# A change to a kernel

A Trainium2 kernel in raw Bass. Each change is traced through the code before it is run; then its result is given, and at the end why.

## The inputs

From the reference program:

~~~python
D_MODEL = 2048
BATCH = 1
SEQ = 256
DEPTH = 2
DEC_BATCH = 8
DEC_SEQ = 8
PAST_LEN = 2048
PAGE_SIZE = 128
N_A_LAYERS = DEPTH // 2
N_B_LAYERS = DEPTH - N_A_LAYERS
CONV_A_WIDTH = 31
FFN_CONV_WIDTH = 3
D_FF = ((8 * D_MODEL // 3 + 255) // 256) * 256
HEAD_DIM = 64
N_HEADS = D_MODEL // HEAD_DIM
N_KV_HEADS = max(1, N_HEADS // 8)
GROUP = N_HEADS // N_KV_HEADS
WINDOW = 128
BLOCK = WINDOW
DN_ALPHA = (2.0 * DEPTH) ** 0.25
DN_BETA = (8.0 * DEPTH) ** -0.25
LN_EPS = 1e-5
NEG_BIG = -1e30
kernel_name = 'yoco_conformer_swa_sink_decoder_step'
_drawn_inputs = setup_inputs
def setup_inputs(seed: int = 0) -> dict:
    key = jax.random.key(seed)
    ks = jax.random.split(key, 32)
    nrm = lambda k, shape, scale: jax.random.normal(k, shape, dtype=jnp.float32) * scale
    D, F, KVW = D_MODEL, D_FF, N_KV_HEADS * HEAD_DIM
    return {
        'x_prompt': nrm(ks[0], (BATCH, SEQ, D), 1.0),
        'x_sample': nrm(ks[1], (DEC_BATCH, DEC_SEQ, D), 1.0),
        'state_conv_a': nrm(ks[2], (N_A_LAYERS, DEC_BATCH, CONV_A_WIDTH - 1, D), 0.5),
        'state_ffn_conv': nrm(ks[3], (DEPTH, DEC_BATCH, FFN_CONV_WIDTH - 1, F), 1.0),
        'cache_k_win': nrm(ks[4], (DEC_BATCH, WINDOW, N_KV_HEADS, HEAD_DIM), 1.0),
        'cache_v_win': nrm(ks[5], (DEC_BATCH, WINDOW, N_KV_HEADS, HEAD_DIM), 1.0),
        'a_w_in': nrm(ks[6], (N_A_LAYERS, D, 2 * D), D ** -0.5),
        'a_b_in': nrm(ks[7], (N_A_LAYERS, 2 * D), 0.02),
        'a_w_dw': nrm(ks[8], (N_A_LAYERS, CONV_A_WIDTH, D), CONV_A_WIDTH ** -0.5),
        'a_b_dw': nrm(ks[9], (N_A_LAYERS, D), 0.02),
        'a_norm_g': 1.0 + nrm(ks[10], (N_A_LAYERS, D), 0.02),
        'a_norm_b': nrm(ks[11], (N_A_LAYERS, D), 0.02),
        'a_w_out': nrm(ks[12], (N_A_LAYERS, D, D), D ** -0.5 * DN_BETA),
        'a_b_out': nrm(ks[13], (N_A_LAYERS, D), 0.02),
        'w_kv': nrm(ks[14], (D, 2 * KVW), D ** -0.5),
        'b_w_q': nrm(ks[15], (N_B_LAYERS, D, N_HEADS * HEAD_DIM), D ** -0.5),
        'b_sinks': nrm(ks[16], (N_B_LAYERS, N_HEADS), 0.5),
        'b_w_o': nrm(ks[17], (N_B_LAYERS, N_HEADS * HEAD_DIM, D), (N_HEADS * HEAD_DIM) ** -0.5 * DN_BETA),
        'f_w_up': nrm(ks[18], (DEPTH, D, 2 * F), D ** -0.5),
        'f_w_dw': nrm(ks[19], (DEPTH, FFN_CONV_WIDTH, F), FFN_CONV_WIDTH ** -0.5),
        'f_b_dw': nrm(ks[20], (DEPTH, F), 0.02),
        'f_w_down': nrm(ks[21], (DEPTH, F, D), F ** -0.5 * DN_BETA),
        'ln_mix_g': 1.0 + nrm(ks[22], (DEPTH, D), 0.02),
        'ln_mix_b': nrm(ks[23], (DEPTH, D), 0.02),
        'ln_ffn_g': 1.0 + nrm(ks[24], (DEPTH, D), 0.02),
        'ln_ffn_b': nrm(ks[25], (DEPTH, D), 0.02),
    }
def setup_inputs(seed=0):
    import zlib
    import numpy as np
    out = dict(_drawn_inputs(seed))
    spreads = {}
    factors = {'a_b_dw': 5.772,
     'a_norm_g': 8.0,
     'a_norm_b': 8.0,
     'a_b_out': 3.623,
     'b_sinks': 4.59,
     'f_b_dw': 8.0}
    for name, (base, spread) in spreads.items():
        noise = np.random.default_rng([zlib.crc32(name.encode()), seed]).standard_normal(out[name].shape)
        drawn = base * np.exp(spread * noise) if base else spread * noise
        out[name] = __import__('jax').numpy.asarray(drawn.astype(out[name].dtype))
    for name, factor in factors.items():
        out[name] = (out[name] * factor).astype(out[name].dtype)
    return out
~~~

## The kernel

This version passes the check below. Parts that the changes do not touch are left out, as marked.

~~~python
from contextlib import ExitStack, nullcontext
from collections import namedtuple
import numpy as np
import concourse.bass as bass
from concourse import mybir
F32 = mybir.dt.float32
F32R = mybir.dt.float32r
ALU = mybir.AluOpType
ACT = mybir.ActivationFunctionType
AXX = mybir.AxisListType.X
P = 128
D = 2048
KD = D // P
SEQ = 256
NB, NQ = 8, 8
NS = NB * NQ
T = SEQ + NS
# ... lines 18 to 20 left out
LAYERS = 2
CW = 31
HIST = CW - 1
FW = 3
SEG = 8
NSEG = T // SEG
PSEG = SEQ // SEG
SEGW = HIST + SEG
HD = 64
NH = 32
WINDOW = 128
SKEYS = WINDOW + NQ
ALPHA = float((2.0 * LAYERS) ** 0.25)
EPS = 1e-5
QSCALE = float(HD ** -0.5)
# ... lines 36 to 40 left out
MASKED = 1e35
TX = T + 2
DEFERRED = 7
# ... lines 44 to 46 left out
GQ = KD // 2
UNITS = 2
ROUNDS = 2 * NB // UNITS
Phase = namedtuple("Phase", "name base groups kt")
def phases():
    out, base = {}, 0
    order = [("w_in", 2 * KD, 8), ("w_out", KD, 8)]
    for l in range(LAYERS):
        if l == 1:
            order += [("w_kv", 4, 8), ("w_q", KD, 8), ("w_o0", KD, 4), ("w_o1", KD, 4)]
        for h in range(2):
            order += [(f"up{l}{h}", 2 * HALF, 8), (f"down{l}{h}", KD, HALF // 2)]
    for name, groups, kt in order:
        out[name] = Phase(name, base, groups, kt)
        base += groups
    return out
PARAMS = [("b_in", (2 * KD, 1)), ("w_dw", (KD, CW)), ("b_dw", (KD, 1)), ("norm_g", (KD, 1)), ("norm_b", (KD, 1)),
          ("b_out", (KD, 1)), ("f_w_dw", (LAYERS * KF, FW)), ("f_b_dw", (LAYERS * KF, 1)),
# ... lines 65 to 71 stand in the diff
        n = int(np.prod(shape))
        out[name] = (at, n, shape)
        at += n
    return out, at
def trunk_kernel(nc, io):
    ph = phases()
    pcols, n_params = columns(PARAMS)
    ccols, n_consts = columns(CONSTS)
    with ExitStack() as ctx:
        def sb(name, shape, dt=F32):
            return ctx.enter_context(nc.sbuf_tensor(name, shape, dt))
        def sem(name):
            return ctx.enter_context(nc.semaphore(name))
        def bank(name):
# ... lines 86 to 99 left out
        probs_t = rows4[:, :, :].rearrange("p a b -> p (a b)")[:, 0:6 * P]
        ffn_in = sb("ffn_in", [P, KF, NB, FW - 1])
        ffn_out = sb("ffn_out", [P, KF, NB + 1, FW - 1])
        gate_s = sb("gate_s", [P, NB, FW - 1 + NQ])
        with nc.sbuf_tensor("conv_y", [P, KD, T], F32) as conv_y, \
                nc.sbuf_tensor("u_pad", [P, HIST + T], F32) as u_pad, \
                nc.sbuf_tensor("u_seg", [P, NSEG, SEGW], F32) as u_seg, \
                nc.sbuf_tensor("hist", [P, KD, NB, HIST], F32) as hist, \
# ... lines 108 to 114 stand in the diff
                nc.sbuf_tensor("qo", [P, KD, T], F32) as qo, \
                nc.sbuf_tensor("q_st", [P, 2, SEQ], F32) as q_st, \
                nc.sbuf_tensor("q_s", [P, 2, NB, 8, NQ], F32) as q_s, \
                nc.sbuf_tensor("probs", [P, 2, 3, P], F32) as probs, \
                nc.sbuf_tensor("smx", [P, 6, 6], F32) as smx, \
                nc.sbuf_tensor("mrow", [P, T], F32) as mrow:
            pass
        with nc.sbuf_tensor("behind_h", [P, DEFERRED, 2, T], F32R), \
                nc.sbuf_tensor("ux", [P, 2, KD, TX], F32R) as ux:
# ... lines 124 to 128 left out
        acc = [bank("acc0"), bank("acc1")]
        sc = [bank("sc0"), bank("sc1")]
        pt = [bank("pt0"), bank("pt1")]
        ot = bank("ot")
        st = bank("st")
# ... lines 134 to 136 left out
        def const(name):
            a, n, shape = ccols[name]
            v = consts[:, a:a + n]
            return v.rearrange("p (i t) -> p i t", t=shape[1]) if len(shape) == 2 else v
        ident, ones_mean, ones_tile = const("ident"), const("ones_mean"), const("ones_tile")
        v_t = work[:, :, :]
        probs_s = [ffn_out[:, :, :, :].rearrange("p a b c -> p (a b c)")[:, b * UNITS * SKEYS:(b + 1) * UNITS * SKEYS]
                   .rearrange("p (u k) -> p u k", u=UNITS) for b in range(2)]
        work_flat = work[:, :, :].rearrange("p a b -> p (a b)")
        s_probs_t, s_probs_tn = work_flat[:, 0:UNITS * P], work_flat[:, UNITS * P:2 * UNITS * P]
# ... lines 147 to 151 left out
        raw_loaded = [sem(f"raw_loaded{s}") for s in range(4)]
        hi_ready, lo_ready = sem("hi_ready"), sem("lo_ready")
        multiplied = sem("multiplied")
        bank_read = [sem("bank_read0"), sem("bank_read1")]
        x_loaded = [sem(f"x_loaded{b}") for b in range(NBT)]
        tables_loaded = sem("tables_loaded")
        rhs_hi_ready, rhs_ready = sem("rhs_hi_ready"), sem("rhs_ready")
        zero_ready = sem("zero_ready")
        hist_loaded, state_saved, useg_built = sem("hist_loaded"), sem("state_saved"), sem("useg_built")
        prod_ready, parts_joined = sem("prod_ready"), sem("parts_joined")
        products_summed, sum_taken = sem("products_summed"), sem("sum_taken")
        dve_taps, pool_taps, conv0_done = sem("dve_taps"), sem("pool_taps"), sem("conv0_done")
        shift_ready, shift_taken, shifted = sem("shift_ready"), sem("shift_taken"), sem("shifted")
        squared, square_added = sem("squared"), sem("square_added")
        sum_added, sq_added = sem("sum_added"), sem("sq_added")
        mean_taken = sem("mean_taken")
        mean_ready, mean_squared, moments_ready = sem("mean_ready"), sem("mean_squared"), sem("moments_ready")
        var_ready, std_ready, rstd_ready = sem("var_ready"), sem("std_ready"), sem("rstd_ready")
        centered, scaled, applied = sem("centered"), sem("scaled"), sem("applied")
        ffn_in_loaded, ffn_out_saved = sem("ffn_in_loaded"), sem("ffn_out_saved")
        gate_taken, taps_done, gelu_done = sem("gate_taken"), sem("taps_done"), sem("gelu_done")
# ... lines 173 to 178 stand in the diff
        s_scores_ready, s_scores_read, s_step = sem("s_scores_ready"), sem("s_scores_read"), sem("s_step")
        s_exp_done, s_turned, s_taken = sem("s_exp_done"), sem("s_turned"), sem("s_taken")
        s_out_ready, s_out_read = sem("s_out_ready"), sem("s_out_read")
        att_hi_ready, att_ready = sem("att_hi_ready"), sem("att_ready")
        last_applied, y_saved = sem("last_applied"), sem("y_saved")
        ux_hi_ready, ux_ready, rows_ready = sem("ux_hi_ready"), sem("ux_ready"), sem("rows_ready")
        fix_step, gate_fixed = sem("fix_step"), sem("gate_fixed")
        mid_fix, mid_scaled, mid_shifted, mid_applied = (sem(f"mid_{n}") for n in ("fix", "scaled", "shifted", "applied"))
        late_scaled, late_shifted = sem("late_scaled"), sem("late_shifted")
        late_applied, late_hi_ready, late_ready = sem("late_applied"), sem("late_hi_ready"), sem("late_ready")
# ... lines 189 to 195 left out
            return chunk(p, ip, par_, 0) + 2
        def bank_count(p, ip):
            return p.base // 2 + ip + 1
        RHS_X, RHS_CONV = 0, NBT
        ATT = [(slice(0, 2), slice(0, SEQ)), (slice(2, GQ), slice(0, SEQ)), (slice(0, GQ), slice(SEQ, T)),
               (slice(GQ, KD), slice(0, T))]
        def s_bank(h):
            return sc[0] if h > ROUNDS // 2 and h % 2 else st
        def s_units(h):
            a, first = h // (ROUNDS // 2), UNITS * (h % (ROUNDS // 2))
            return a, [first + u for u in range(UNITS)]
        def over_tiles(row, n):
            return bass.AP(row.tensor, row.offset, [row.ap[0], [0, n], [1, T]])
        order = list(ph.values())
        after = {a.name: b for a, b in zip(order, order[1:])}
        block = ctx.enter_context(nc.Block())
        @block.sync
        def _(sp):
            def load(p, ip, par_, wait=True, chunks=(0, 1)):
                for j in chunks:
# ... lines 216 to 219 left out
                    sp.dma_start(w_raw[:, slot, 0:n], io[p.name][2 * ip + par_, :, j * n:(j + 1) * n]
                                 ).then_inc(raw_loaded[slot], 16)
            for p in order:
                first = 0
                if p.base == 0:
                    def load_x(b):
                        lo, hi = BATCHES[b]
                        sp.dma_start(xr[:, lo:hi, :], io["x"][:, lo:hi, :]).then_inc(x_loaded[b], 16)
# ... lines 228 to 238 left out
                    sp.dma_start(params[:, :], io["params"]).then_inc(tables_loaded, 16)
                    sp.dma_start(consts[:, :], io["consts"]).then_inc(tables_loaded, 16)
                    sp.dma_start(hist[:, 0, :, :], io["conv_state"][:, 0]).then_inc(hist_loaded, 16)
                    load(p, 1, 1)
                    sp.dma_start(hist[:, 1:KD, :, :], io["conv_state"][:, 1:KD]).then_inc(hist_loaded, 16)
# ... lines 244 to 246 left out
            for lo, hi in BATCHES[2:]:
# ... lines 248 to 252 left out
                sp.dma_start(io["y"][:, lo:hi, :], xr[:, lo:hi, :]).then_inc(y_saved, 16)
            sp.wait_ge(y_saved, 16 * (NBT - 2))
        @block.gpsimd
        def _(pool):
            def conv_taps(i):
                for n in range(1, POOL_TAPS):
# ... lines 259 to 261 left out
                    pool.tensor_tensor(prods[:, n, :], prods[:, n, :], prods[:, n - 1, :], ALU.add
                                       ).then_inc(pool_taps, 1)
            conv_taps(0)
            pool.dma_start(ffn_in[:, :, :, :], io["ffn_state"][0]).then_inc(ffn_in_loaded, 16)
            pool.dma_start(io["kc_out"], io["k_cache"][:, NQ:WINDOW, :]).then_inc(kv_saved, 16)
            pool.dma_start(io["vc_out"], io["v_cache"][:, NQ:WINDOW, :]).then_inc(kv_saved, 16)
            with pool.Fori(1, KD - 1) as i:
                conv_taps(i)
            pool.wait_ge(h_ready, KF)
# ... lines 271 to 277 stand in the diff
            pool.dma_start(io["k_new"], k_t[:, :, :]).then_inc(kv_saved, 16)
            pool.dma_start(io["v_new"], v_t).then_inc(kv_saved, 16)
            pool.wait_ge(h_ready, 2 * KF)
            pool.dma_start(io["ffn_state_out"][1], ffn_out[:, :, :, :]).then_inc(ffn_out_saved, 16)
            pool.wait_ge(state_saved, 16 * KD)
# ... lines 283 to 285 left out
        def _(pe):
            def project_chunk(p, ip, par_, j, hi, lo, rhs_wait=None, width=T):
                slot = 2 * par_ + j
                if j == 0 and not (p.base == 0 and isinstance(ip, int) and ip == 0):
                    pe.wait_ge(bank_read[par_], bank_count(p, ip) - 1)
                pe.wait_ge(lo_ready, splits(p, ip, par_, j))
                for i in range(p.kt):
# ... lines 293 to 296 left out
                    out = acc[par_][:, 0:width]
# ... lines 298 to 300 left out
                    mm = pe.matmul(out, wl, hi[:, k, 0:width], start=False, stop=last)
                mm.then_inc(multiplied, 1)
# ... lines 303 to 305 left out
            def project_first_pair(p, hi, lo, event):
                for par_ in range(2):
                    if p.base:
                        pe.wait_ge(bank_read[par_], bank_count(p, 0) - 1)
                for b, (first, end) in enumerate(BATCHES):
                    pe.wait_ge(rhs_ready, event + b + 1)
                    for par_ in range(2):
                        for k in range(first, end):
# ... lines 314 to 321 left out
                            mm = pe.matmul(out, wl, hi[:, k, :], start=False, stop=(k == KD - 1))
                            if i == p.kt - 1:
                                n = {(0, 0): 1, (1, 0): 0, (0, 1): 2, (1, 1): 1}[(par_, j)]
                                if n:
                                    mm.then_inc(multiplied, n)
# ... lines 327 to 340 left out
            def find_shift(p, n):
                pe.wait_ge(bank_read[0], bank_count(p, 0))
                pe.matmul(st[:, 0:T], ones_tile, xr[:, 0, :], start=True, stop=True).then_inc(shift_ready, 1)
# ... lines 344 to 359 left out
            def finish_moments(p, n):
                pe.wait_ge(bank_read[1], bank_count(p, p.groups // 2 - 1))
                pe.matmul(st[:, 0:T], ones_mean, xr[:, KD - 1, :], start=False, stop=True).then_inc(mean_ready, 1)
                pe.wait_ge(squared, KD * (n + 1))
                pe.matmul(ot[:, 0:T], ones_mean, work[:, 1, :], start=False, stop=True).then_inc(moments_ready, 1)
            p = ph["w_in"]
            def add_moments(i, between=None):
                first, last = isinstance(i, int) and i == 0, isinstance(i, int) and i == KD - 1
                pe.wait_ge(shifted, i + 1)
                mm = pe.matmul(st[:, 0:T], ones_mean, conv_y[:, i, :], start=first, stop=last)
                if last:
                    mm.then_inc(mean_ready, 1)
# ... lines 372 to 374 left out
                pe.matmul(ot[:, 0:T], ones_mean, work[:, 1, :], start=first, stop=last).then_inc(
# ... lines 376 to 382 left out
            pe.matmul(pt[1][:, 0:T], ones_tile, conv_y[:, 0, :], start=True, stop=True).then_inc(shift_ready, 1)
# ... lines 384 to 390 left out
            def sum_products():
                for n in range(POOL_TAPS):
                    pe.wait_ge(prod_ready, POOL_TAPS * (KD - 1) + n + 1)
                    pe.matmul(pt[0][:, 0:T], ident, prods[:, n, :], start=(n == 0),
# ... lines 395 to 423 left out
            p = ph["w_q"]
            def turn_v():
                pe.wait_ge(bank_read[0], bank_count(ph["w_kv"], 1))
                pe.wait_ge(bank_read[1], bank_count(ph["w_kv"], 1))
                for b in range(2):
# ... lines 429 to 454 stand in the diff
                        tr = pe.transpose(pt[r][:, c * P:(c + 1) * P], probs[:, r, c, :], ident)
                tr.then_inc(probs_turned, 1)
            def weigh_values(pair, par_, a, first=False):
                t = 2 * pair + par_
# ... lines 459 to 488 stand in the diff
                bank = s_bank(h)
# ... lines 490 to 511 stand in the diff
                if h is not None:
                    sample_scores(h)
                project_chunk(p, ip, 0, 1, xhx, xlx, width=TX)
                turn_probs(ip - 1, 1)
# ... lines 516 to 521 left out
                turn_probs(ip, 0)
                weigh_values(ip - 1, 1, a1)
                if h is not None:
                    sample_values(h)
                scores(ip, 1, a2)
            project_chunk(p, 0, 0, 0, xhx, xlx, width=TX)
            turn_v()
# ... lines 529 to 535 stand in the diff
                q_pair(ip, 0, 0)
            for ip in range(KD // 4, KD // 2):
                q_pair(ip, 0 if ip == KD // 4 else 1, 1, h=ip - KD // 4)
            last = KD // 2 - 1
            p = ph["w_o0"]
            ah, al = xh[:, 0:GQ, :], xl[:, 0:GQ, :]
            pe.wait_ge(att_ready, 3)
            for g in range(KD):
# ... lines 544 to 549 left out
                if g == 1:
                    turn_probs(last, 1)
# ... lines 552 to 575 left out
        def _(act):
            def split_hi(p, ip, par_, wait=True, chunks=(0, 1)):
                for j in chunks:
                    slot, n = 2 * par_ + j, p.kt * P
                    act.wait_ge(raw_loaded[slot], 16 * bank_count(p, ip))
                    if wait:
                        act.wait_ge(multiplied, chunk(p, ip, par_, j) - 3)
                    act.copy(w_hi[:, slot, 0:n], w_raw[:, slot, 0:n]).then_inc(hi_ready, 1)
# ... lines 584 to 596 left out
            def square(n, k, src, dst):
                act.wait_ge(shifted, KD * n + k + 1)
                act.activation(dst, src, ACT.Square).then_inc(squared, 1)
            def find_std(n):
                act.wait_ge(mean_ready, n + 1)
                act.copy(shift, st[:, 0:T]).then_inc(mean_taken, 1)
# ... lines 603 to 605 left out
                act.activation(rstd, rstd, ACT.Sqrt, bias=const("eps")).then_inc(std_ready, 1)
# ... lines 607 to 615 left out
            def late_affine(l, s):
                lo, hi = LATE[s]
                act.wait_ge(late_shifted, NLATE * l + s + 1)
                for k in range(lo, hi):
                    act.activation(xr[:, k, :], xr[:, k, :], ACT.Identity, bias=par("mix_b")[:, k + KD * l, :],
                                   scale=par("mix_g")[:, k + KD * l, :]).then_inc(late_applied, 1)
                act.wait_ge(late_applied, KD * l + hi)
                act.copy(xh[:, lo:hi, :], xr[:, lo:hi, :]).then_inc(late_hi_ready, 1)
            def norm(n, src, fn, g, b, l, nxt, rhs):
# ... lines 625 to 628 left out
                for bt, (lo, hi) in enumerate(BATCHES):
# ... lines 630 to 632 left out
                    for k in range(lo, hi):
                        act.activation(src[:, k, :], src[:, k, :], fn, bias=par(b)[:, k + KD * l, :],
                                       scale=par(g)[:, k + KD * l, :]).then_inc(applied, 1)
                    if rhs is not None:
                        act.wait_ge(applied, KD * m + hi)
                        act.copy(xh[:, lo:hi, :], src[:, lo:hi, :]).then_inc(rhs_hi_ready, 1)
# ... lines 639 to 641 left out
            for bt, (lo, hi) in enumerate(BATCHES):
                act.wait_ge(x_loaded[bt], 16)
                act.copy(xh[:, lo:hi, :], xr[:, lo:hi, :]).then_inc(rhs_hi_ready, 1)
# ... lines 645 to 710 left out
            def residual(p, n):
# ... lines 712 to 728 left out
                def body(ip, end):
# ... lines 730 to 736 left out
                    else:
# ... lines 738 to 740 left out
                        act.wait_ge(bank_read[1], bank_count(p, ip))
# ... lines 742 to 750 left out
            def ffn(l):
# ... lines 752 to 757 left out
                for h in range(2):
                    p = ph[f"up{l}{h}"]
                    def body(i, end, early=False, fixed=False):
# ... lines 761 to 769 left out
                        act.activation(work[:, 0, :], acc[0][:, 0:T], ACT.Identity, bias=par("f_b_dw")[:, tile, :],
                                       scale=taps[:, 2:3])
# ... lines 772 to 776 left out
                        act.wait_ge(bank_read[0], bank_count(p, i))
                        act.activation(work[:, 0, :], work[:, 0, :], ACT.Gelu).then_inc(gelu_done, 1)
                        act.wait_ge(bank_read[1], bank_count(p, i))
                        act.copy(hh[:, i, :], work[:, 1, :]).then_inc(h_hi_ready, 1)
# ... lines 781 to 793 left out
            def mid_affine(s):
                lo, hi = MID[s]
                act.wait_ge(mid_shifted, s + 1)
                for k in range(lo, hi):
                    act.activation(xr[:, k, :], xr[:, k, :], ACT.Identity, bias=par("ffn_b")[:, k, :],
                                   scale=par("ffn_g")[:, k, :]).then_inc(mid_applied, 1)
# ... lines 800 to 806 left out
            p = ph["w_q"]
            def take_probs(pair, par_):
                t = 2 * pair + par_
# ... lines 810 to 812 left out
                act.copy(probs_t[:, 0:3 * P], pt[0][:, 0:3 * P])
                act.copy(probs_t[:, 3 * P:6 * P], pt[1][:, 0:3 * P]).then_inc(probs_taken, 1)
            def exponentials(pair, par_, a):
                t = 2 * pair + par_
# ... lines 817 to 825 left out
            def sample_exponentials(h):
                a = s_units(h)[0]
                act.wait_ge(s_step, 6 * h + 2)
                for u in range(UNITS):
                    act.activation(probs_s[h % 2][:, u, :], probs_s[h % 2][:, u, :], ACT.Exp, bias=s_negmax[:, u:u + 1],
                                   accum_out=s_rowsum[:, u:u + 1])
                act.activation(s_sinkexp, s_negmax, ACT.Exp, bias=par("sinks_s")[:, a, :]).then_inc(s_exp_done, 1)
            def sample_take_probs(h):
                act.wait_ge(s_turned, h + 1)
                if h == 0:
                    act.wait_ge(kv_saved, 64)
# ... lines 837 to 843 stand in the diff
            def q_pair(ip, a, h=None, end=False):
                nxt = (after[p.name], 0) if end else (p, ip + 1)
                if h is not None:
                    sample_exponentials(h)
                split_hi(*nxt, 0)
# ... lines 849 to 852 left out
                if end:
                    act.wait_ge(multiplied, chunk(p, ip, 1, 0) + 1)
                    act.wait_ge(out_read, GQ)
                    att_hi(0)
                    att_hi(1)
                split_hi(*nxt, 1)
                take_probs(ip, 0)
                if end:
                    act.wait_ge(s_out_read, NB)
                    att_hi(2)
# ... lines 863 to 873 stand in the diff
            with act.Fori(1, KD // 4) as ip:
                q_pair(ip, 0)
            for ip in range(KD // 4, KD // 2):
                q_pair(ip, 1, h=ip - KD // 4, end=(ip == KD // 2 - 1))
            last = KD // 2 - 1
            p = ph["w_o0"]
            for g in range(KD):
# ... lines 881 to 897 left out
                if g == 11:
                    act.wait_ge(s_out_read, 2 * NB)
# ... lines 900 to 905 left out
            norm(4, xr, ACT.Identity, "ffn_g", "ffn_b", 1, None, None)
        @block.vector
        def _(dve):
# ... lines 909 to 932 left out
            def find_rstd(n):
                dve.wait_ge(moments_ready, n + 1)
                dve.wait_ge(mean_squared, n + 1)
                dve.tensor_tensor(rstd, ot[:, 0:T], work[:, 0, :], ALU.subtract).then_inc(var_ready, 1)
# ... lines 937 to 942 left out
            def unscaled_lo(n, k):
                hi, lo, name, l = unscaled[n]
                dve.wait_ge(ux_hi_ready, (KD + 2) * (n - 1) + 2 + k + 1)
                dve.scalar_tensor_tensor(lo[:, k, 0:T], xr[:, k, :], par(name + "_g")[:, k + KD * l, :],
                                         hi[:, k, 0:T].bitcast(F32), ALU.mult, ALU.subtract).then_inc(ux_ready, 1)
# ... lines 948 to 965 left out
            def fix_gate(l, i):
# ... lines 967 to 969 left out
                dve.tensor_tensor(work[:, 1, :], acc[0][:, 0:T], rstd, ALU.mult).then_inc(fix_step, 1)
# ... lines 971 to 976 left out
            def fix_value(l, i):
                steps = 4 * (DEFERRED * l + i)
                dve.tensor_tensor(work[:, 1, :], acc[1][:, 0:T], rstd, ALU.mult).then_inc(fix_step, 1)
# ... lines 980 to 983 left out
            def norm(n, src, nxt, rhs):
# ... lines 985 to 993 left out
                dve.tensor_tensor(rstd, ot[:, 0:T], work[:, 0, :], ALU.subtract).then_inc(var_ready, 1)
# ... lines 995 to 999 left out
                def scale(bt):
# ... lines 1001 to 1019 left out
                if rhs is None:
                    lo, hi = BATCHES[-1]
                    dve.wait_ge(scaled, NBT * (m + 1))
                    for k in range(lo, hi):
                        at = k + KD * (LAYERS - 1)
# ... lines 1025 to 1045 left out
            def conv_taps(i, first=False):
# ... lines 1047 to 1059 left out
                for tap in range(2, DVE_TAPS):
                    dst = sums[tap % 2]
# ... lines 1062 to 1165 left out
            def ffn(l, n_norm, rhs):
# ... lines 1167 to 1170 left out
                for h in range(2):
                    p = ph[f"up{l}{h}"]
                    def body(i, end, early=False, fixed=False):
# ... lines 1174 to 1183 left out
                        dve.scalar_tensor_tensor(gy[:, 1:SEQ], acc[0][:, 0:SEQ - 1], taps[:, 1:2], gy[:, 1:SEQ],
                                                 ALU.mult, ALU.add).then_inc(taps_done, 1)
                        dve.scalar_tensor_tensor(gy_s, gate_s[:, :, 1:1 + NQ], taps[:, 1:2], gy_s,
                                                 ALU.mult, ALU.add).then_inc(taps_done, 1)
                        dve.wait_ge(taps_done, 3 * tile + 1)
                        dve.scalar_tensor_tensor(gy[:, 2:SEQ], acc[0][:, 0:SEQ - 2], taps[:, 0:1], gy[:, 2:SEQ],
                                                 ALU.mult, ALU.add).then_inc(taps_done, 1)
                        dve.wait_ge(taps_done, 3 * tile + 2)
                        dve.scalar_tensor_tensor(gy_s, gate_s[:, :, 0:NQ], taps[:, 0:1], gy_s,
                                                 ALU.mult, ALU.add).then_inc(bank_read[0], 1)
# ... lines 1194 to 1200 left out
                        if fixed:
                            dve.scalar_tensor_tensor(work[:, 1, :], acc[1][:, 0:T], acc[1][:, T + 1:T + 2], gy,
                                                     ALU.add, ALU.mult).then_inc(bank_read[1], 1)
                        else:
                            dve.tensor_tensor(work[:, 1, :], gy, acc[1][:, 0:T], ALU.mult).then_inc(bank_read[1], 1)
# ... lines 1206 to 1223 left out
            def fix_bank(par_, steps):
                dve.tensor_tensor(acc[par_][:, 0:T], acc[par_][:, 0:T], rstd, ALU.mult).then_inc(mid_fix, 1)
                dve.wait_ge(mid_fix, steps + 1)
                dve.scalar_tensor_tensor(acc[par_][:, 0:T], mrow[:, :], acc[par_][:, T:T + 1], acc[par_][:, 0:T],
                                         ALU.mult, ALU.add).then_inc(mid_fix, 1)
# ... lines 1229 to 1236 left out
            for ip, dst in enumerate([k_t, v_t]):
                for par_ in range(2):
                    dve.wait_ge(multiplied, group_done(p, ip, par_))
                    fix_bank(par_, 2 * (2 * ip + par_))
                    dve.tensor_scalar(dst[:, par_, :], acc[par_][:, 0:T], acc[par_][:, T + 1:T + 2], None, ALU.add
                                      ).then_inc(bank_read[par_], 1)
# ... lines 1243 to 1246 left out
            def softmax_max(pair, par_, a):
# ... lines 1248 to 1250 left out
                dist = const("dist").rearrange("p a b -> p (a b)")
                for r in range(2):
                    dve.wait_ge(scores_ready, 2 * t + r + 1)
                    dve.scalar_tensor_tensor(probs[:, r, :, :].rearrange("p a b -> p (a b)"), dist,
                                             const("negslope")[:, 8 * a + 8 * r + t, :], sc[r][:, 0:3 * P],
                                             ALU.mult, ALU.add).then_inc(scores_read, 1)
# ... lines 1257 to 1263 left out
                for r in range(2):
                    dve.tensor_scalar(negmax[:, 2 * r:2 * r + 2], rm[:, r, 0:2], par("sinks")[:, 8 * a + 8 * r + t, :],
                                      -1.0, ALU.max, ALU.mult).then_inc(softmax_step, 1)
            def softmax_divide(pair, par_):
                t = 2 * pair + par_
                dve.wait_ge(exp_done, t + 1)
                dve.tensor_tensor(denom, rowsum, sinkexp, ALU.add).then_inc(softmax_step, 1)
# ... lines 1271 to 1273 left out
                for r in range(2):
                    dve.tensor_scalar(probs[:, r, 0, :], probs[:, r, 0, :], rdenom[:, 2 * r:2 * r + 1], None,
                                      ALU.mult).then_inc(softmax_step, 1)
                    dve.tensor_scalar(probs[:, r, 1:3, :], probs[:, r, 1:3, :], rdenom[:, 2 * r + 1:2 * r + 2], None,
                                      ALU.mult).then_inc(softmax_step, 1)
            def take_out(pair, par_):
                t = 2 * pair + par_
                dve.wait_ge(out_ready, t + 1)
                dve.tensor_copy(qo[:, t, 0:SEQ], ot[:, 0:SEQ]).then_inc(out_read, 1)
            def take_q(ip, par_, a):
# ... lines 1284 to 1290 stand in the diff
            def sample_max(h):
                a = s_units(h)[0]
                pr = probs_s[h % 2]
                if h == 0:
                    dve.wait_ge(ffn_out_saved, 16)
                elif h > 1:
                    dve.wait_ge(s_turned, h - 1)
                dve.wait_ge(s_scores_ready, h + 1)
                for u in range(UNITS):
                    dve.scalar_tensor_tensor(pr[:, u, :], const("dist_s"), const("negslope_s")[:, a, :],
                                             s_bank(h)[:, u * SKEYS:(u + 1) * SKEYS], ALU.mult, ALU.add
                                             ).then_inc(s_scores_read, 1)
                dve.wait_ge(s_scores_read, UNITS * (h + 1))
                dve.tensor_reduce(s_negmax, pr, AXX, ALU.max).then_inc(s_step, 1)
                dve.wait_ge(s_step, 6 * h + 1)
                dve.tensor_scalar(s_negmax, s_negmax, par("sinks_s")[:, a, :], -1.0, ALU.max, ALU.mult
                                  ).then_inc(s_step, 1)
            def sample_divide(h):
                pr = probs_s[h % 2]
                dve.wait_ge(s_exp_done, h + 1)
                dve.tensor_tensor(s_denom, s_rowsum, s_sinkexp, ALU.add).then_inc(s_step, 1)
                dve.wait_ge(s_step, 6 * h + 3)
                dve.reciprocal(s_rdenom, s_denom).then_inc(s_step, 1)
                dve.wait_ge(s_step, 6 * h + 4)
                for u in range(UNITS):
                    dve.tensor_scalar(pr[:, u, :], pr[:, u, :], s_rdenom[:, u:u + 1], None, ALU.mult
                                      ).then_inc(s_step, 1)
# ... lines 1318 to 1327 stand in the diff
                dve.tensor_tensor(xl[:, tiles, cols], qo[:, tiles, cols], xh[:, tiles, cols], ALU.subtract
                                  ).then_inc(att_ready, 1)
            def q_pair(ip, a, h=None, end=False, start=False):
                nxt = (after[p.name], 0) if end else (p, ip + 1)
                if h is not None:
# ... lines 1333 to 1397 left out
_OUT = {
    "y": (P, KD, T),
    "conv_state_out": (P, KD, NB + 1, HIST),
    "ffn_state_out": (LAYERS, P, KF, NB + 1, FW - 1),
    "k_new": (P, 2, T),
    "v_new": (P, 2, T),
    "kc_out": (NB, WINDOW - NQ, 4 * HD),
    "vc_out": (NB, WINDOW - NQ, 4 * HD),
# ... lines 1406 to 1409 left out
def _feature_tiles(v):
    v = v.reshape(v.shape[:-1] + (v.shape[-1] // P, P))
    return np.moveaxis(np.moveaxis(v, -1, 0), -1, 1)
def _pack(table, values):
    cols = []
    for name, shape in table:
        v = np.asarray(values[name], np.float32)
        cols.append(np.broadcast_to(v, (P,) + v.shape[1:]).reshape(P, -1))
    return np.concatenate(cols, axis=1)
def _constants():
    row = np.arange(P, dtype=np.float32)[:, None]
    col = np.arange(P, dtype=np.float32)[None, :]
    own = np.where(row >= col, row - col, MASKED)
    before = np.where(col >= row, WINDOW + row - col, MASKED)
    q = (np.arange(P) % NQ).astype(np.float32)[:, None]
    key = np.arange(SKEYS, dtype=np.float32)[None, :]
    d = WINDOW + q - key
    slopes = np.float32(2.0) ** (np.float32(-8.0) * np.arange(1, NH + 1, dtype=np.float32) / np.float32(NH))
    return {
        "ident": np.eye(P), "ones_mean": np.full((P, P), 1.0 / D),
# ... lines 1430 to 1435 stand in the diff
    import concourse.bacc as _bacc
    from concourse.bass_utils import run_bass_kernel_spmd as _run
    a = {k: np.asarray(v) for k, v in inputs.items()}
    tokens = np.concatenate([a["x_prompt"].reshape(SEQ, D), a["x_sample"].reshape(NS, D)])
    wq = a["b_w_q"][0].reshape(D, 2, 2, 8, HD).transpose(0, 1, 3, 2, 4).reshape(D, D)
    wo = a["b_w_o"][0].reshape(2, 2, 8, HD, D).transpose(0, 2, 1, 3, 4).reshape(D, D)
# ... lines 1442 to 1445 left out
    arrays["w_kv"], arrays["w_q"] = _stream(a["w_kv"]), _stream(wq)
    arrays["w_o0"], arrays["w_o1"] = _stream(wo[:D // 2]), _stream(wo[D // 2:])
    for l in range(LAYERS):
        up = _stream(a["f_w_up"][l]).reshape(2, KF, P, D)
        for h in range(2):
            part = slice(h * HALF, (h + 1) * HALF)
# ... lines 1452 to 1454 left out
    arrays["ffn_state"] = np.stack([_feature_tiles(s) for s in a["state_ffn_conv"]])
    kc = a["cache_k_win"].reshape(NB, WINDOW, 2, P)
    arrays["k_cache_t"] = kc.transpose(3, 2, 0, 1)
    arrays["k_cache"] = a["cache_k_win"].reshape(NB, WINDOW, 4 * HD)
    arrays["v_cache"] = a["cache_v_win"].reshape(NB, WINDOW, 4 * HD)
    def per_layer(v):
        v = np.stack([_feature_tiles(x) for x in v], axis=1)
        return v.reshape(P, -1, 1)
    sinks = a["b_sinks"][0]
    arrays["params"] = _pack(PARAMS, {
# ... lines 1465 to 1467 left out
        "f_w_dw": np.concatenate([_feature_tiles(x) for x in a["f_w_dw"]], axis=1),
# ... lines 1469 to 1475 left out
    io, feed = {}, {}
    for name, v in arrays.items():
        v = np.ascontiguousarray(v)
        feed[f"in_{name}"] = v
        io[name] = nc.dram_tensor(f"in_{name}", v.shape, F32, kind="ExternalInput").ap()
    for name, shape in _OUT.items():
        io[name] = nc.dram_tensor(f"out_{name}", shape, F32, kind="ExternalOutput").ap()
    trunk_kernel(nc, io)
    got = _run(nc, [feed], core_ids=[0]).results[0]
# ... lines 1485 to 1491 left out
    new = [tokens_of(o["k_new"]), tokens_of(o["v_new"])]
# ... lines 1493 to 1497 left out
~~~

## The check

Each version is built for the chip and then run in the instruction-level simulator with its race detector on. The run must end, and the outputs must be finite and agree with the reference within bounds. A version can fail by a data race, a semaphore race, a deadlock, NaN or inf, wrong values, a read of memory that it has not written, or a refusal by the build. The simulator fills memory that was never written with NaN and refuses most reads of bytes that still belong to an earlier tile.

## Change 1, to the kernel above

~~~diff
--- before.py
+++ after.py
@@ -65,7 +65,7 @@
           ("mix_g", (LAYERS * KD, 1)), ("mix_b", (LAYERS * KD, 1)), ("ffn_g", (LAYERS * KD, 1)),
           ("ffn_b", (LAYERS * KD, 1)), ("sinks", (NH, 1)), ("sinks_s", (2, 1))]
 CONSTS = [("ident", (P,)), ("ones_mean", (P,)), ("ones_tile", (P,)), ("dist", (3, P)), ("dist_s", (SKEYS,)),
-          ("negslope", (NH, 1)), ("negslope_s", (2, 1)), ("eps", (1,))]
+          ("negslope", (NH, 1)), ("negslope_s", (2, 1)), ("eps", (1,)), ("own_rows", (UNITS,))]
 def columns(table):
     at, out = 0, {}
     for name, shape in table:
@@ -108,7 +108,7 @@
                 nc.sbuf_tensor("prods", [P, POOL_TAPS, T], F32) as prods:
             pass
         with nc.sbuf_tensor("k_t", [P, 2, T], F32) as k_t, \
-                nc.sbuf_tensor("kc_t", [P, 2, NB, WINDOW], F32) as kc_t, \
+                nc.sbuf_tensor("kc_t", [P, 2, NB, SKEYS], F32) as kc_t, \
                 nc.sbuf_tensor("v_c", [P, NB, 4 * HD], F32) as v_c, \
                 nc.sbuf_tensor("v_p", [P, 2, 4 * HD], F32) as v_p, \
                 nc.sbuf_tensor("v_n", [P, NB, 4 * HD], F32) as v_n, \
@@ -173,6 +173,7 @@
         h_hi_ready, h_ready = sem("h_hi_ready"), sem("h_ready")
         cache_loaded, kv_saved = sem("cache_loaded"), sem("kv_saved")
         v_transposed, v_taken = sem("v_transposed"), sem("v_taken")
+        new_keys_placed, q_ready = sem("new_keys_placed"), sem("q_ready")
         scores_ready, scores_read, softmax_step = sem("scores_ready"), sem("scores_read"), sem("softmax_step")
         exp_done, probs_turned, probs_taken = sem("exp_done"), sem("probs_turned"), sem("probs_taken")
         out_ready, out_read = sem("out_ready"), sem("out_read")
@@ -271,7 +272,7 @@
             pool.dma_start(io["ffn_state_out"][0], ffn_out[:, :, :, :]).then_inc(ffn_out_saved, 16)
             pool.dma_start(ffn_in[:, :, :, :], io["ffn_state"][1]).then_inc(ffn_in_loaded, 16)
             pool.wait_ge(multiplied, 2 * ph["w_kv"].base)
-            pool.dma_start(kc_t[:, :, :, :], io["k_cache_t"]).then_inc(cache_loaded, 16)
+            pool.dma_start(kc_t[:, :, :, 0:WINDOW], io["k_cache_t"]).then_inc(cache_loaded, 16)
             pool.dma_start(v_c[:, :, :], io["v_cache"].rearrange("n k c -> k n c")).then_inc(cache_loaded, 16)
             pool.wait_ge(bank_read[0], bank_count(ph["w_kv"], 1))
             pool.wait_ge(bank_read[1], bank_count(ph["w_kv"], 1))
@@ -429,26 +430,27 @@
                     for a in range(2):
                         pe.transpose(pt[0][:, b * 256 + a * P:b * 256 + (a + 1) * P],
                                      v_t[:, a, b * P:(b + 1) * P], ident)
-                for n in range(NB):
-                    dst = [sc[0], sc[1], pt[1], ot][n // 2]
+                rows = UNITS * NQ
+                for m in range(NB // UNITS):
+                    dst, at = [pt[1], ot][m // 2], (m % 2) * 256
                     for a in range(2):
-                        tr = pe.transpose(dst[0:NQ, (n % 2) * 256 + a * P:(n % 2) * 256 + (a + 1) * P],
-                                          v_t[:, a, SEQ + n * NQ:SEQ + (n + 1) * NQ], ident)
+                        tr = pe.transpose(dst[0:rows, at + a * P:at + (a + 1) * P],
+                                          v_t[:, a, SEQ + m * rows:SEQ + (m + 1) * rows], ident)
                 tr.then_inc(v_transposed, 1)
             def scores(pair, par_, a, first=False):
                 t = 2 * pair + par_
-                pe.wait_ge(bank_read[par_], bank_count(p, pair))
-                if first:
-                    pe.wait_ge(v_taken, 1)
-                else:
+                pe.wait_ge(q_ready, t + 1)
+                if not first:
                     pe.wait_ge(scores_read, 2 * t)
                 for r in range(2):
                     rows = slice(HD * r, HD * r + HD)
                     pe.matmul(sc[r][:, 0:P], q_st[rows, par_, 0:P], k_t[rows, a, 0:P], start=True, stop=True)
                     pe.matmul(sc[r][:, P:3 * P], q_st[rows, par_, P:2 * P], k_t[rows, a, 0:2 * P],
                               start=True, stop=True).then_inc(scores_ready, 1)
-            def turn_probs(pair, par_):
+            def turn_probs(pair, par_, first=False):
                 t = 2 * pair + par_
+                if first:
+                    pe.wait_ge(v_taken, 1)
                 pe.wait_ge(softmax_step, 10 * t + 10)
                 for r in range(2):
                     for c in range(3):
@@ -459,30 +461,30 @@
                 pe.wait_ge(probs_taken, t + 1)
                 if not first:
                     pe.wait_ge(out_read, t)
+                rows = [slice(HD * r, HD * r + HD) for r in range(2)]
+                head = [slice((2 * a + r) * HD, (2 * a + r + 1) * HD) for r in range(2)]
                 for r in range(2):
-                    rows, head = slice(HD * r, HD * r + HD), slice((2 * a + r) * HD, (2 * a + r + 1) * HD)
-                    pr = [probs_t[:, (3 * r + c) * P:(3 * r + c + 1) * P] for c in range(3)]
-                    pe.matmul(ot[rows, 0:P], v_p[:, 0, head], pr[0], start=True, stop=True)
-                    pe.matmul(ot[rows, P:2 * P], v_p[:, 0, head], pr[1], start=True, stop=False)
-                    mm = pe.matmul(ot[rows, P:2 * P], v_p[:, 1, head], pr[2], start=False, stop=True)
+                    pe.matmul(ot[rows[r], 0:2 * P], v_p[:, 0, head[r]], probs_t[:, 3 * r * P:(3 * r + 2) * P],
+                              start=True, stop=False)
+                for r in range(2):
+                    mm = pe.matmul(ot[rows[r], P:2 * P], v_p[:, 1, head[r]], probs_t[:, (3 * r + 2) * P:(3 * r + 3) * P],
+                                   start=False, stop=True)
                 mm.then_inc(out_ready, 1)
             def sample_scores(h):
                 a, batch = s_units(h)
                 bank = s_bank(h)
                 if h == 0:
                     pe.wait_ge(cache_loaded, 32)
+                    pe.wait_ge(new_keys_placed, 1)
                 if h == GQ // 2 + 1:
                     pe.wait_ge(scores_read, 2 * KD)
                 elif h:
                     pe.wait_ge(s_out_read, UNITS * (h if h <= GQ // 2 else h - 1))
                 for u, n in enumerate(batch):
-                    new = slice(SEQ + n * NQ, SEQ + (n + 1) * NQ)
                     for half in range(2):
                         rows = slice(HD * half, HD * half + HD)
                         q = q_s[rows, a, n, :, :].rearrange("p g q -> p (g q)")
-                        pe.matmul(bank[rows, u * SKEYS:u * SKEYS + WINDOW], q, kc_t[rows, a, n, :],
-                                  start=True, stop=True)
-                        mm = pe.matmul(bank[rows, u * SKEYS + WINDOW:(u + 1) * SKEYS], q, k_t[rows, a, new],
+                        mm = pe.matmul(bank[rows, u * SKEYS:(u + 1) * SKEYS], q, kc_t[rows, a, n, :],
                                        start=True, stop=True)
                 mm.then_inc(s_scores_ready, 1)
             def sample_turn(h):
@@ -490,22 +492,17 @@
                 pe.wait_ge(s_step, 6 * h + 6)
                 for u in range(UNITS):
                     pe.transpose(bank[:, u * P:(u + 1) * P], probs_s[h % 2][:, u, 0:WINDOW], ident)
-                    tr = pe.transpose(bank[0:NQ, (UNITS + u) * P:(UNITS + u + 1) * P],
-                                      probs_s[h % 2][:, u, WINDOW:SKEYS], ident)
-                tr.then_inc(s_turned, 1)
+                pe.transpose(bank[0:UNITS * NQ, UNITS * P:(UNITS + 1) * P], probs_s[h % 2][:, :, WINDOW:SKEYS], ident
+                             ).then_inc(s_turned, 1)
             def sample_values(h):
                 a, batch = s_units(h)
                 bank = s_bank(h)
                 pe.wait_ge(s_taken, h + 1)
+                heads, new = slice(2 * a * HD, 2 * (a + 1) * HD), slice(0, UNITS * NQ)
                 for u, n in enumerate(batch):
-                    for half in range(2):
-                        rows = slice(HD * half, HD * half + HD)
-                        head = slice((2 * a + half) * HD, (2 * a + half + 1) * HD)
-                        cols = slice(u * P + HD * half, u * P + HD * half + HD)
-                        pe.matmul(bank[rows, u * HD:(u + 1) * HD], v_c[:, n, head], s_probs_t[:, cols],
-                                  start=True, stop=False)
-                        mm = pe.matmul(bank[rows, u * HD:(u + 1) * HD], v_n[0:NQ, n, head], s_probs_tn[0:NQ, cols],
-                                       start=False, stop=True)
+                    out = bank[:, u * P:(u + 1) * P]
+                    pe.matmul(out, v_c[:, n, heads], s_probs_t[:, u * P:(u + 1) * P], start=True, stop=False)
+                    mm = pe.matmul(out, v_n[new, n, heads], s_probs_tn[new, 0:P], start=False, stop=True)
                 mm.then_inc(s_out_ready, 1)
             def q_pair(ip, a1, a2, h=None):
                 project_chunk(p, ip, 0, 0, xhx, xlx, width=TX)
@@ -529,7 +526,7 @@
             project_chunk(p, 0, 0, 1, xhx, xlx, width=TX)
             scores(0, 0, 0, first=True)
             project_group(p, 0, 1, xhx, xlx, width=TX)
-            turn_probs(0, 0)
+            turn_probs(0, 0, first=True)
             scores(0, 1, 0)
             q_pair(1, 0, 0)
             with pe.Fori(2, KD // 4) as ip:
@@ -837,7 +834,8 @@
                 else:
                     act.wait_ge(s_out_ready, h)
                 act.copy(s_probs_t, s_bank(h)[:, 0:UNITS * P])
-                act.copy(s_probs_tn[0:NQ, :], s_bank(h)[0:NQ, UNITS * P:2 * UNITS * P]).then_inc(s_taken, 1)
+                new = slice(0, UNITS * NQ)
+                act.copy(s_probs_tn[new, 0:P], s_bank(h)[new, UNITS * P:(UNITS + 1) * P]).then_inc(s_taken, 1)
             def att_hi(b):
                 tiles, cols = ATT[b]
                 act.copy(xh[:, tiles, cols], qo[:, tiles, cols]).then_inc(att_hi_ready, 1)
@@ -863,11 +861,17 @@
                 exponentials(ip, 1, a)
             act.wait_ge(v_transposed, 1)
             act.copy(v_p[:, :, :], pt[0][:, :].rearrange("p (b c) -> p b c", b=2))
-            for n2, src in enumerate([sc[0], sc[1], pt[1], ot]):
-                cp = act.copy(v_n[0:NQ, 2 * n2:2 * n2 + 2, :], src[0:NQ, :].rearrange("p (b c) -> p b c", b=2))
+            new = slice(0, UNITS * NQ)
+            own_n = v_n[:, :, :].rearrange("p (d i u) c -> p d i u c", i=2, u=UNITS)
+            for d, src in enumerate([pt[1], ot]):
+                for u in range(UNITS):
+                    cp = act.activation(own_n[new, d, :, u, :], src[new, :].rearrange("p (i c) -> p i c", i=2),
+                                        ACT.Identity, scale=const("own_rows")[new, u:u + 1])
             cp.then_inc(v_taken, 1)
             split_hi(p, 1, 0)
             exponentials(0, 0, 0)
+            act.copy(kc_t[:, :, :, WINDOW:SKEYS], k_t[:, :, SEQ:T].rearrange("p a (n q) -> p a n q", q=NQ)
+                     ).then_inc(new_keys_placed, 1)
             split_hi(p, 1, 1)
             take_probs(0, 0)
             exponentials(0, 1, 0)
@@ -1284,7 +1288,8 @@
                 dve.wait_ge(multiplied, group_done(p, ip, par_))
                 fix_bank(par_, 2 * (4 + 2 * ip + par_))
                 c2 = acc[par_][:, T + 1:T + 2]
-                dve.tensor_scalar(q_st[:, par_, :], acc[par_][:, 0:SEQ], c2, QSCALE, ALU.add, ALU.mult)
+                dve.tensor_scalar(q_st[:, par_, :], acc[par_][:, 0:SEQ], c2, QSCALE, ALU.add, ALU.mult
+                                  ).then_inc(q_ready, 1)
                 dve.tensor_scalar(q_s[:, a, :, 2 * ip + par_ - 8 * a, :],
                                   acc[par_][:, SEQ:T].rearrange("p (n q) -> p n q", q=NQ), c2, QSCALE,
                                   ALU.add, ALU.mult).then_inc(bank_read[par_], 1)
@@ -1318,10 +1323,14 @@
             def sample_take_out(h):
                 a, batch = s_units(h)
                 dve.wait_ge(s_out_ready, h + 1)
-                for u, n in enumerate(batch):
-                    dve.tensor_copy(qo[:, GQ * a:GQ * (a + 1), SEQ + n * NQ:SEQ + (n + 1) * NQ],
-                                    s_bank(h)[:, u * HD:(u + 1) * HD].rearrange("p (t q) -> p t q", q=NQ)
-                                    ).then_inc(s_out_read, 1)
+                for half in range(2):
+                    rows = slice(HD * half, HD * half + HD)
+                    for u, n in enumerate(batch):
+                        at = u * P + HD * half
+                        cp = dve.tensor_copy(qo[rows, GQ * a:GQ * (a + 1), SEQ + n * NQ:SEQ + (n + 1) * NQ],
+                                             s_bank(h)[rows, at:at + HD].rearrange("p (t q) -> p t q", q=NQ))
+                        if half == 1:
+                            cp.then_inc(s_out_read, 1)
             def att_lo(b):
                 tiles, cols = ATT[b]
                 dve.wait_ge(att_hi_ready, b + 1)
@@ -1430,6 +1439,7 @@
         "ones_tile": np.full((P, P), 1.0 / P), "dist": np.stack([own, before, own], axis=1),
         "dist_s": np.where((d >= 0) & (d <= WINDOW), d, MASKED),
         "eps": np.full((P, 1), EPS), "negslope": -slopes[None, :, None],
+        "own_rows": (np.arange(P)[:, None] // NQ == np.arange(UNITS)[None, :]),
         "negslope_s": -np.repeat(slopes.reshape(2, 2 * 8), NQ, axis=1).T[:, :, None],
     }
 def kernel(**inputs):
~~~

### Trace

1. Hunks in order. CONSTS gains `own_rows` (2 columns). `kc_t` grows from 128 to 136 keys, 2·8·8·4 = 512 bytes per partition. Semaphores `new_keys_placed` and `q_ready` are new. The cache DMA fills `kc_t[..., 0:WINDOW]`. `turn_v` turns two batches at once into pt[1] and ot, no longer into sc. `scores` waits on `q_ready` in place of `bank_read` and `v_taken`; `turn_probs(first=True)` takes over `v_taken`. `weigh_values` merges two matmuls. `sample_scores` uses one matmul over 136 keys, `sample_turn` one transpose for both new-key blocks, and `sample_values` full 128-row outputs. ACT copies 16 rows of `s_probs_tn`, builds a masked `v_n` and places the new keys. `take_q` increments `q_ready` on the `q_st` write. `sample_take_out` copies per half. `_constants` gains `own_rows`.

2. Do the masked values line up? For m = 3, `dst` is ot, `at` = 256, and rows 0 to 15 are tokens 48 to 63, batches 6 and 7. `own_n` splits n as (d i u), so d=1, i=1 gives n = 6 + u. Its scale column u is 1 only where row // 8 == u, so v_n[0:16, 7] keeps rows 8 to 15 and zeros the rest. The constant is P by 2, `columns` counts 2, and `_pack` casts the booleans to float32. The values match.

3. `sample_turn` takes `probs_s[:, :, WINDOW:SKEYS]`, [128, 2, 8], into [16, 128]: row 8u + key. The value matmul for u contracts all 16 rows, and the masked `v_n` cancels the other batch. The operand has two free dims where the other transposes have one. An access pattern can express that; whether the builder's transpose insists on a two-dimensional operand is not printed. This is a small build risk.

4. `sample_values` writes `bank[:, u * P:(u + 1) * P]` after `s_taken` h+1, so ACT has finished with the bank. For u=0 the start matmul and its closing one are both issued before u=1's start clears the bits, so no partial sum is lost. The wanted blocks are rows of half r by columns u·128 + 64r. `sample_take_out` reads exactly those, with source and destination both starting at partition 0 or 64. The count stays 2 per round, and both increments sit on the half 1 copies, issued last on the FIFO VectorE queue. The waits of `s_out_read` keep their numbers.

5. `weigh_values` opens ot rows 0:64 and then rows 64:128 with start=True, and only afterwards adds `v_p[:, 1]` to each. Does the second start wipe the first group's bits? The Trainium skill's PSUM page says the clear covers the bank in the written 32-partition quadrants only. These groups share no quadrant, so both adds accumulate. Columns 0:128 never see stop=True; that page says `last_mm` has no observable effect. The products are v0·c0 in 0:128, and v0·c1 + v1·c2 in 128:256, as before.

6. Is dropping `v_taken` from the first `scores` safe? Scores write sc[0] and sc[1], which `turn_v` no longer touches. pt is written first by `turn_probs(0, 0, first=True)`, which waits for `v_taken`; ot is written later still on the same queue. ACT increments `v_taken` before `exponentials(0, 0, 0)`, so there is no cycle.

7. New keys: ACT writes `kc_t[..., 128:136]` from `k_t` after `exponentials(0, 0, 0)`. `k_t` was complete before PE passed the `bank_read` waits in `turn_v`, and ACT follows `v_transposed`. The DMA writes the disjoint columns 0:128. PE waits for `cache_loaded` 32 and `new_keys_placed` 1. The order (n, q) agrees with token SEQ + 8n + q. The growth of 512 + 8 bytes is small; the total cannot be formed.

8. `q_ready`: `take_q` now issues the `q_st` write with `.then_inc(q_ready, 1)`, then the `q_s` write with `.then_inc(bank_read[par_], 1)`. `scores(pair, par_)` reads only `q_st`, and value t+1 matches: t = 0 waits 1, t = 7 waits 8. Refilling acc is still guarded in `project_chunk` by `bank_read[par_]` ≥ `bank_count - 1`. So scores and acc both close.

9. What else did the removed `bank_read[par_]` wait cover? It also ordered `q_s`. The reader is `sample_scores`: `q = q_s[rows, a, n, :, :]`, all eight tiles of the half. Round h=0 runs in `q_pair(4, 0, 1, h=0)` with a=0 and needs tiles 0 to 7. Tile 7 is written by `take_q(3, 1)`, whose last instruction increments bank_read[1] to bank_count(p, 3).

10. Follow PE up to that read. `q_pair(3)` ends with `scores(3, 1)`: it waits for q_ready 8 and scores_read 14. q_ready 8 fires at the end of the `q_st` write, before the tile 7 `q_s` write completes. Then `project_chunk(p, 4, 0, 0)` waits for bank_read[0] at pair 3, which covers tile 6 but not tile 7, and for `lo_ready` of chunk (4, 0, 0). Then comes `sample_scores(0)`: cache_loaded and new_keys_placed, both met much earlier, with no `scores_read` or `s_out_read` wait at h=0. The first bank_read[1] wait for pair 3 is in `project_chunk(p, 4, 1, 0)`, after this read. Before the change, `scores(3, 1)` waited for exactly that value.

11. Could another VectorE increment close it indirectly? One issued after `take_q(3, 1)` would be needed. Candidates are `softmax_step` 70 in `turn_probs(3, 0)`, from `softmax_divide(3, 0)`, and `lo_ready` for (4, 0, 0). VectorE's `q_pair` body is left out, so their place relative to `take_q(3, 1)` is not shown. ACT's version splits the next pair's parity 0 chunks at the top of the pair, and PE needs `softmax_divide(3, 0)` directly after group (3, 1). Both hint at an earlier place than `take_q(3, 1)`, but do not prove it. If so, nothing orders the `q_s` tile 7 write against the PE read.

12. Later rounds: h=1 runs in pair 5, after PE has waited for bank_read[1] of pair 3. For a=1, tile 15 is read at h=4 in the output phase, after `att_ready` 3 and further projection waits. Only h=0 is exposed.

13. Weighing: masks, shapes, PSUM bits and counts hold. The open place is `q_s` tile 7 at `sample_scores(0)`, where the removed `bank_read[1]` wait has no printed replacement. In time the write would nearly always land first, behind a score group and a whole projection chunk, so values would stay right, but a race detector goes by order. The forecast is a data race on `q_s`. The main alternative is a pass, should the hidden VectorE order cover it; a refusal of the three-dimensional transpose operand is less likely.

Verdict before the run: it fails with a data race (chance of passing: 42 in 100).

### Result

The version was refused by the build.

~~~text
AssertionError: matmul: the stationary operand (lhsT) lowers to [[792, 128], [136, 2], [1, 8]], which must be a [K, M] pattern with exactly one free dimension (got 3 dims including the partition dim); slice or rearrange lhsT so its free dims merge (the compiler back end: "RHS AP can only have one free dimension")
  line 286, in trunk_kernel: @block.tensor
  line 535, in _: q_pair(ip, 0 if ip == KD // 4 else 1, 1, h=ip - KD // 4)
  line 517, in q_pair: sample_turn(h)
  line 495, in sample_turn: pe.transpose(bank[0:UNITS * NQ, UNITS * P:(UNITS + 1) * P], probs_s[h % 2][:, :, WINDOW:SKEYS], ident
~~~

## Trying a fix

Step 3 named this risk. `probs_s[h % 2][:, :, WINDOW:SKEYS]` is the refused lhsT: [792, 128] is its partition dim, and [136, 2] and [1, 8] cannot merge. Each unit needs one contiguous 16-column window, with its new keys on the rows that the masked `v_n` keeps.

~~~diff
--- before.py
+++ after.py
@@ -493,6 +493,10 @@
                 for u in range(UNITS):
                     pe.transpose(bank[:, u * P:(u + 1) * P], probs_s[h % 2][:, u, 0:WINDOW], ident)
-                pe.transpose(bank[0:UNITS * NQ, UNITS * P:(UNITS + 1) * P], probs_s[h % 2][:, :, WINDOW:SKEYS], ident
-                             ).then_inc(s_turned, 1)
+                flat = probs_s[h % 2].rearrange("p u k -> p (u k)")
+                for u in range(UNITS):
+                    at = (u + 1) * WINDOW
+                    tr = pe.transpose(bank[0:UNITS * NQ, (UNITS + u) * P:(UNITS + u + 1) * P],
+                                      flat[:, at:at + UNITS * NQ], ident)
+                tr.then_inc(s_turned, 1)
             def sample_values(h):
                 a, batch = s_units(h)
@@ -503,5 +507,6 @@
                     out = bank[:, u * P:(u + 1) * P]
                     pe.matmul(out, v_c[:, n, heads], s_probs_t[:, u * P:(u + 1) * P], start=True, stop=False)
-                    mm = pe.matmul(out, v_n[new, n, heads], s_probs_tn[new, 0:P], start=False, stop=True)
+                    mm = pe.matmul(out, v_n[new, n, heads], s_probs_tn[new, u * P:(u + 1) * P],
+                                   start=False, stop=True)
                 mm.then_inc(s_out_ready, 1)
             def q_pair(ip, a1, a2, h=None):
@@ -836,5 +841,5 @@
                 act.copy(s_probs_t, s_bank(h)[:, 0:UNITS * P])
                 new = slice(0, UNITS * NQ)
-                act.copy(s_probs_tn[new, 0:P], s_bank(h)[new, UNITS * P:(UNITS + 1) * P]).then_inc(s_taken, 1)
+                act.copy(s_probs_tn[new, :], s_bank(h)[new, UNITS * P:2 * UNITS * P]).then_inc(s_taken, 1)
             def att_hi(b):
                 tiles, cols = ATT[b]
~~~

Windows 128:144 and 256:272 have one free dimension. They put new keys on rows 0:8 for u=0 and 8:16 for u=1; the other rows hold finite cached probabilities that meet zeros in `v_n`. Counts stay, and 512 bank columns and 256 copied columns fit. The race of steps 9 to 11, on tile 7 of `q_s` at `sample_scores(0)`, was hidden by the refusal and is left alone, so failure is more likely than a pass. Chance of passing: 32 in 100.

The patched version failed with a data race.

~~~text
RaceCondition: Single-core race (core 0)
READ(q_s) without proper synchronization with prior op WRITE(q_s) which is DVE instruction #1372, but this READ is only synchronized with DVE instructions through #1371.
Prior Instruction I-10329 : DVE TensorScalarPtr out=[dt.float32@q_s_set:R[DVE_tmp_10327][[1024, 128], [64, 8], [1, 8]]] in=[dt.float32@acc1_set+256:[[512, 128], [1, 64]], dt.float32@acc1_set+321:[[512, 128], [1, 1]], 0.125] op0=AluOpType.add reverse0=False op1=AluOpType.mult reverse1=False apply_transpose=False is_tensor_scalar_addr=False is_scalar_tensor_tensor=False is_tensor_tensor_scan=False negate_second_output=False  update:S[bank_read1]++1
[cut]
~~~

### A second try, on top of the first

The refusal is gone and the race it hid now shows, the one of steps 9 to 11. The unordered WRITE is VectorE #1372, the last instruction of `take_q`: it reads acc1 from column 256, writes `q_s` and increments bank_read1. The READ is ordered only through #1371, which fits the `q_st` write before it that increments `q_ready`. The message is cut and prints neither the reader nor the tile; by the code they are `sample_scores(0)` and tile 7. `scores(3, 1)` waits for `q_ready` 8 and no longer for bank_read[1] of pair 3. The repair supplies that count before the first `q_s` read. At h == 0 it leaves `scores` on `q_ready`. Bank_read[0] of pair 3 is already awaited by `project_chunk(p, 4, 0, 0)`, and round 4 follows `att_ready` 3.

~~~diff
--- before.py
+++ after.py
@@ -477,4 +477,5 @@
                     pe.wait_ge(cache_loaded, 32)
                     pe.wait_ge(new_keys_placed, 1)
+                    pe.wait_ge(bank_read[1], bank_count(ph["w_q"], KD // 4 - 1))
                 if h == GQ // 2 + 1:
                     pe.wait_ge(scores_read, 2 * KD)
~~~

The new wait asks for the increment that #1372 itself carries, and bank_read[0] already covers the even tiles, so all eight tiles are ordered before the read. The value is the one `scores(3, 1)` awaited earlier in PE's queue before the change, so no cycle arises and no count moves. Left are a hidden fault in later rounds, in the shifted buffers behind `kc_t`, or in the values of the window transposes; a pass is likelier. Chance of passing: 80 in 100.

The patched version passed the check.

The pass confirms that the window transposes give right values and that the one wait closes the `q_s` race; the patched version was not run on a chip. The patch cures both faults. It gives up the single transpose of both new-key blocks, so a second transpose and the full-width `s_probs_tn` copy return. `scores` keep `q_ready`. Round 4 passes without a wait of its own, though VectorE's order there is partly left out.

## Why change 1 failed

For the build, a stationary operand must, outside DoubleRow, lower to exactly one free dimension, as its message states for this transpose. Two free dims with counts above 1, as here, merge into one only where the outer step equals the inner step times the inner count. Before the change each transpose took one unit's keys, a single run.

The race has its own rule: an increment on a VectorE compute instruction vouches for that instruction and the VectorE compute before it, not for the next write. `q_ready` stands on the write before the `q_s` write. The old wait of `scores` for `bank_read` covered both.

On a chip. The build refuses this version, so no program exists and nothing reaches a chip.

The trace in hindsight. Step 3 had the right operand: "The operand has two free dims where the other transposes have one." It then rested on "An access pattern can express that" and called the matter "a small build risk". That left open whether the dims merge. `SKEYS` is 136 and the slice keeps 8, so the steps 136 and 1 cannot merge. By contrast `q_s[rows, a, n, :, :].rearrange("p g q -> p (g q)")` is contiguous and becomes one dimension. Step 13 then ranked the refusal below a race and below a pass, although a refusal comes before any run. Its summary that "masks, shapes, PSUM bits and counts hold" was too wide, since the shape of this operand was what the build refused.

The race that steps 9 to 11 suspected on `q_s` at `sample_scores(0)` was real: it showed once the refusal was gone. The wait for `bank_read[1]` of pair 3, put back at h = 0 alone, closed it. That agrees with step 12, which held that only that round was exposed. The forecast thus named a true fault of the change, but not the one that stopped this version.

To carry over. When a change merges matmuls or transposes by slicing across an outer dimension, write the stationary operand's [step, count] pairs and check that its free dims merge into one: the outer step must equal the inner step times the inner count. When a wait is moved to an earlier increment, list every later read or write that the old wait also ordered.
